# A change to a kernel

A Trainium2 kernel in raw Bass. Each change is traced through the code before it is run; then its result is given, and at the end why.

## The inputs

From the reference program:

~~~python
D_MODEL = 1024
BATCH = 1
SEQ = 1024
DEPTH = 2
DEC_BATCH = 8
DEC_SEQ = 4
PAST_LEN = 1024
PAGE_SIZE = 128
HEAD_DIM = 128
N_MEM = 256
ML_HEADS = 4
ML_W = ML_HEADS * HEAD_DIM
ML_CHUNK = 128
GM_GROUPS = 4
GM_GW = 128
GM_W = GM_GROUPS * GM_GW
GM_CHUNK = 128
AT_HEADS = 8
AT_KV_HEADS = 2
AT_W = AT_HEADS * HEAD_DIM
KV_W = AT_KV_HEADS * HEAD_DIM
IDX_HEADS = 8
IDX_DIM = 64
TOPK_MAX = 256
Q_BLOCK = 128
XA_HEADS = 4
XA_W = XA_HEADS * HEAD_DIM
ROPE_THETA = 500000.0
ROPE_FRAC = 4
NORM_EPS = 1e-6
N_EVEN = (DEPTH + 1) // 2
N_ODD = DEPTH // 2
EVEN_SPLITS = (ML_W, ML_W, ML_W, ML_W, ML_HEADS, ML_HEADS, ML_W,
               GM_W, GM_W, GM_W,
               XA_W, XA_W)
ODD_SPLITS = (AT_W, KV_W, KV_W, AT_W,
              IDX_HEADS * IDX_DIM, IDX_HEADS, IDX_DIM,
              XA_W, XA_W)
EVEN_IN = sum(EVEN_SPLITS)
ODD_IN = sum(ODD_SPLITS)
EVEN_OUT = ML_W + GM_W + XA_W
ODD_OUT = AT_W + XA_W
kernel_name = 'hybrid_mlstm_gmlp_dsa_decoder_step'
~~~

The reference program's inputs, by name, type and shape:

~~~text
x_prompt: float32 [1, 1024, 1024]
x_sample: float32 [8, 4, 1024]
state_mlstm_C: float32 [1, 8, 4, 128, 128]
state_mlstm_n: float32 [1, 8, 4, 128]
state_mlstm_m: float32 [1, 8, 4]
cache_attn_k: float32 [1, 80, 128, 2, 128]
cache_attn_v: float32 [1, 80, 128, 2, 128]
cache_idx_k: float32 [1, 80, 128, 64]
cache_mem_k: float32 [2, 8, 256, 4, 128]
cache_mem_v: float32 [2, 8, 256, 4, 128]
page_table: int32 [8, 8]
mem_prompt: float32 [1, 256, 1024]
norm_even: float32 [1, 1024]
w_in_even: float32 [1, 1024, 5128]
b_if_even: float32 [1, 8]
mlstm_hnorm: float32 [1, 512]
gmlp_ln_g: float32 [1, 512]
gmlp_ln_b: float32 [1, 512]
gmlp_w: float32 [1, 4, 128, 128]
gmlp_b: float32 [1, 4, 128]
w_out_even: float32 [1, 1536, 1024]
norm_odd: float32 [1, 1024]
w_in_odd: float32 [1, 1024, 4168]
attn_qn: float32 [1, 128]
attn_kn: float32 [1, 128]
w_out_odd: float32 [1, 1536, 1024]
w_mem_kv: float32 [2, 1024, 1024]
mem_qn: float32 [2, 128]
mem_kn: float32 [2, 128]
~~~

## The kernel

This version passes the check below. Parts that the changes do not touch are left out, as marked.

~~~python
import concourse.bass as bass
from concourse import mybir
from contextlib import ExitStack
import numpy as np
F32 = mybir.dt.float32
F32R = mybir.dt.float32r
ALU = mybir.AluOpType
ACT = mybir.ActivationFunctionType
AX = mybir.AxisListType
P = 128
D = 1024
KC = D // P
SEQ = 1024
NB, NT = 8, 4
SMP = NB * NT
TOK = SEQ + SMP
# ... lines 17 to 20 left out
MC = MEM // P
QH, KVH = 8, 2
IH, ID = 8, 64
PAGES = 8
# ... lines 25 to 30 left out
CW = 512
# ... lines 32 to 38 left out
class Stage:
# ... lines 40 to 49 left out
    def sem(self, name, n=None):
        if n is not None:
            return [self.sem(f"{name}{i}") for i in range(n)]
        sem = self.ctx.enter_context(self.nc.semaphore(f"{self.name}_{name}"))
        self.nums.append(sem.num)
        return sem
# ... lines 56 to 80 left out
        self.eng, self.sem, self.base, self.n, self.per = eng, sem, 0, 0, 0
# ... lines 82 to 87 left out
def split(dve, link, x, hi, lo):
    link(dve.tensor_copy(hi, x))
    return dve.tensor_tensor(lo, x, hi, ALU.subtract)
def products(pe, out, terms):
    last = len(terms) - 1
# ... lines 93 to 95 left out
        ins = pe.matmul(out, xl, wh, start=False, stop=(k == last))
# ... lines 97 to 148 left out
def normed_transpose(nc, c, name, x_of, gamma):
    with Stage(nc, name) as s:
# ... lines 151 to 156 left out
        x_in, gam_in = s.sem("x_in", 2), s.sem("gamma_in")
# ... lines 158 to 161 left out
        def _(sp):
            sp.dma_start(gam[:, :], gamma.to_broadcast([P, D])).then_inc(gam_in, 16)
            def load(t, u, n, rows):
                sp.wait_ge(xt, t + 1)
                sp.dma_start(x[u][0:rows, :], x_of(t, rows)).then_inc(x_in[u], 16)
            each_tile(sp, load)
        @block.scalar
        def _(act):
            def squares(t, u, n, rows):
                act.wait_ge(x_in[u], n * 16)
# ... lines 172 to 176 left out
        def _(pool):
# ... lines 178 to 180 left out
            pool.dma_start(c.w_small[:, :, :], c.w_small_from).then_inc(c.small_in, 16)
            def rstds(t, u, n, rows):
                v, r = ssq[0:rows, u:u + 1], rstd[0:rows, u:u + 1]
                pool.wait_ge(sq, t + 1)
                link.at(t * 2)
                link(nc.gpsimd.tensor_tensor(v, v, c.inv_d[0:rows, 0:1], ALU.mult))
                link(nc.gpsimd.tensor_tensor(v, v, c.eps[0:rows, 0:1], ALU.add))
                nc.gpsimd.tensor_tensor(r, v, c.half[0:rows, 0:1], ALU.pow).then_inc(rs, 1)
# ... lines 189 to 221 left out
def projection_memory(c, L, w, small):
    c.xh, c.xl = (L.sb(n, [P, KC, TOK], F32R) for n in ("xT_hi", "xT_lo"))
    c.w_small, c.small_in = L.sb("w_small", [P, KC, small.shape[-1]]), L.pool_sem("small_in")
    c.w_small_from = small
    c.w, c.wraw, c.w_in = w, [L.sb(f"w{u}", [P, KC, CW]) for u in range(2)], L.pool_sem("w_in", 2)
# ... lines 227 to 229 left out
def project(nc, c, name, h, runs):
    RING, PER = 6, 2 * (TILES + 1)
    with Stage(nc, name) as s:
# ... lines 233 to 238 left out
        stored = s.sem("stored", RING)
# ... lines 240 to 271 left out
        def _(pe):
            pe.sem_inc(mm, PER)
            def tiles(i, funcs):
                for u, t, r, b, rows in order():
# ... lines 276 to 279 left out
                    products(nc.tensor, ps[b][0:rows, :],
                             [((c.xh[:, k, to], c.xl[:, k, to]), (wh[u][:, k, :], wl[u][:, k, :]))
                              for k in range(KC)]).then_inc(mm, 1)
            pairs(pe, tiles)
        @block.scalar
        def _(act):
            act.sem_inc(ev, RING)
            for r in range(RING):
                act.sem_inc(stored[r], 16)
            def evacuate(i, funcs):
                for u, t, r, b, rows in order():
                    act.wait_ge(mm, i * PER + PER + r + 1)
                    act.wait_ge(stored[b], (i * (PER // RING) + r // RING + 1) * 16)
# ... lines 293 to 295 left out
        def _(sp):
            def store(i, funcs):
                for u, t, r, b, rows in order():
                    sp.wait_ge(ev, i * PER + RING + r + 1)
# ... lines 300 to 302 left out
            for r in range(RING):
                sp.wait_ge(stored[r], (sum(n for n, _ in runs) * (PER // RING) + 1) * 16)
def project_gates(nc, c):
    with Stage(nc, "gates") as s:
# ... lines 307 to 309 left out
        N = TOK // 3
# ... lines 311 to 314 left out
        def _(dve):
            nc.vector.memset(w[:, :, :], 0.0).then_inc(laid, 1)
            dve.wait_ge(laid, 1)
            dve.wait_ge(c.small_in, 16)
            nc.vector.tensor_copy(w[:, :, 0:NH], c.w_small[:, :, 0:NH]).then_inc(laid, 1)
            nc.vector.tensor_copy(w[:, :, 32:32 + NH], c.w_small[:, :, NH:2 * NH]).then_inc(laid, 1)
            dve.wait_ge(laid, 3)
            split(nc.vector, Link(dve, chain), w[:, :, :], wh[:, :, :], wl[:, :, :]).then_inc(laid, 1)
# ... lines 323 to 327 left out
        def _(pe):
            pe.wait_ge(laid, 4)
            for j in range(3):
                to = slice(j * N, j * N + N)
                products(nc.tensor, ps[j][0:36, 0:N],
                         [((wh[:, k, :], wl[:, k, :]), (c.xh[:, k, to], c.xl[:, k, to]))
                          for k in range(KC)]).then_inc(mm, 1)
# ... lines 335 to 367 left out
def memory_keys(nc, c, a, o):
    with Stage(nc, "memkv") as s:
        mem = s.sb("mem", [P, MC, D])
# ... lines 371 to 373 left out
        qn = s.sb("qn", [P, 2])
# ... lines 375 to 386 left out
        def _(sp):
            sp.dma_start(mem[:, :, :], a["mem_prompt"][0].rearrange("(m p) d -> p m d", p=P)).then_inc(mem_in, 16)
# ... lines 389 to 391 left out
            sp.dma_start(kn[:, :, :], a["mem_kn"].unsqueeze(0).broadcast_to([P, 2, HD])).then_inc(gam_in, 16)
            sp.dma_start(qn[:, :], a["mem_qn"].rearrange("l d -> d l")).then_inc(gam_in, 16)
# ... lines 394 to 427 left out
        def _(act):
# ... lines 429 to 440 left out
            for j in range(4):
                l, m = j // 2, j % 2
                act.wait_ge(kt, j + 1)
                nc.scalar.activation(c.keysT[l][:, :, P * m:P * m + P], heads(pt[j][:, :]), ACT.Copy,
                                     scale=qn[:, l:l + 1]).then_inc(kte, 1)
# ... lines 446 to 470 left out
def memory_attention(nc, c, a, layer, h, cq, cg, y, cy):
    with Stage(nc, f"memattn{layer}") as s:
# ... lines 473 to 485 left out
        qn = s.sb("qn", [P, 1])
# ... lines 487 to 494 left out
        k_in, v_in, n_in = s.pool_sem("ck_in"), s.pool_sem("cv_in"), s.pool_sem("qn_in")
# ... lines 496 to 536 left out
        def _(pool):
            pool.dma_start(qn[:, :], a["mem_qn"][layer].unsqueeze(1)).then_inc(n_in, 16)
            link = Link(pool, pc)
            nc.gpsimd.memset(eps[:, :], EPS * HD)
            def rstds(t, u, n, rows=P):
                link.at(t)
                pool.wait_ge(q_in[u], n * 16)
                pool.wait_ge(red, t + 1)
                nc.gpsimd.tensor_tensor(sq[0:rows, :], xq[u][0:rows, :], xq[u][0:rows, :], ALU.mult)\
                    .then_inc(squ, 1)
                pool.wait_ge(red, t + 2)
                v = ssq[u][0:rows, :]
                link(nc.gpsimd.tensor_tensor(v, v, eps[0:rows, :], ALU.add))
                nc.gpsimd.tensor_tensor(v, v, c.half[0:rows, 0:NH], ALU.pow).then_inc(rs, 1)
            def cached(b):
                for to, cache, sem in ((ck, "cache_mem_k", k_in), (cv, "cache_mem_v", v_in)):
                    src = a[cache][layer, bass.ds(b, 1)].rearrange("o (m p) h d -> p (o m) (h d)", p=P)
                    pool.dma_start(to[:, bass.ds(b, 1)].rearrange("p o m n -> p (o m) n"), src).then_inc(sem, 16)
# ... lines 555 to 562 left out
        def _(pe):
            def queries(t, u, n):
# ... lines 565 to 650 left out
        def _(act):
# ... lines 652 to 681 left out
            for b in range(NB):
                act.wait_ge(ktr, 2 * b + 1)
                nc.scalar.activation(ckT[:, b, :, 0:P], heads(psP[:, 0:512]), ACT.Copy, scale=qn[:, 0:1]).then_inc(kca, 1)
# ... lines 685 to 741 left out
def mlstm(nc, c, a, o):
    T = TILES
    with Stage(nc, "mlstm") as s:
        li, lf, f, m, b, av, M, negM = (s.sb(n, [NH, TOK]) for n in ("li", "lf", "f", "m", "b", "a", "M", "negM"))
        keep = s.sb("keep", [NH, SEQ])
        bias = s.sb("bias", [P, 1])
        before, last, fade = (s.sb(n, [NH, 16]) for n in ("m_before", "M_last", "fade"))
# ... lines 749 to 754 left out
        qT, kT, Z, Pt = ([s.sb(f"{n}{u}", [P, CW]) for u in range(2)] for n in ("qT", "kT", "z", "pt"))
# ... lines 756 to 779 left out
        x_in, gt_in, stored, outs = s.sem("qkv_in", 2), s.sem("gates_in", 2), s.sem("stored", 2), s.sem("outs")
# ... lines 781 to 791 left out
        def smp(ap):
# ... lines 793 to 796 left out
        def _(sp):
            for r in stored:
                sp.sem_inc(r, 16)
            sp.dma_start(bias[0:NH, :], a["b_if_even"][0, 0:NH].unsqueeze(1)).then_inc(par_in, 16)
            sp.dma_start(bias[32:32 + NH, :], a["b_if_even"][0, NH:2 * NH].unsqueeze(1)).then_inc(par_in, 16)
            sp.dma_start(before[:, NB:2 * NB], a["state_mlstm_m"][0].rearrange("b h -> h b")).then_inc(m0_in, 16)
            sp.dma_start(hg[:, :], a["mlstm_hnorm"].broadcast_to([P, CW])).then_inc(hg_in, 16)
            def load(t, u, rows=P, first=False):
# ... lines 805 to 807 left out
                sp.dma_start(q[u][0:rows, :], c.h_even[r, E_Q:E_Q + CW]).then_inc(x_in[u], 16)
                sp.dma_start(k[u][0:rows, :], c.h_even[r, E_K:E_K + CW]).then_inc(x_in[u], 16)
                sp.dma_start(v[u][0:rows, :, 0:HD], heads(c.h_even[r, E_V:E_V + CW])).then_inc(x_in[u], 16)
# ... lines 811 to 833 left out
            sp.dma_start(o[4][0, 0].unsqueeze(1), m[:, SEQ - 1:SEQ]).then_inc(outs, 16)
            sp.dma_start(o[7][0].rearrange("b h -> h b"), smp(m)[:, :, NT - 1]).then_inc(outs, 16)
# ... lines 836 to 869 left out
        def _(pe):
# ... lines 871 to 880 left out
            nc.tensor.transpose(psN[:, 0:32], n0[:, :], c.ident[0:32, 0:32]).then_inc(n0t, 1)
            def turned(t, u, n, rows=P):
                pe.wait_ge(x_in[u], n * 48)
# ... lines 884 to 958 left out
            nc.tensor.transpose(psI[0:NB * NH, 0:HD], C0[:, :, HD], c.ident[:, :]).then_inc(fin, 1)
        @block.scalar
        def _(act):
# ... lines 962 to 965 left out
            nc.scalar.activation(f[:, :], f[:, :], ACT.Ln, bias=1.0).then_inc(e2, 1)
# ... lines 967 to 1001 left out
        def _(dve):
# ... lines 1003 to 1121 left out
            qn = psI[0:SMP, 512:512 + NH * NB].rearrange("p (h b) -> p h b", h=NH)
            s4 = sq[0:SMP, 0:NH * NB].rearrange("p (h b) -> p h b", h=NH)
            V.tensor_tensor(s4, qn, bc(c.of_seq[0:SMP, :], 1, NH), ALU.mult).then_inc(qnm, 1)
# ... lines 1125 to 1149 left out
def gmlp(nc, c, a, o):
    T = TILES
    with Stage(nc, "gmlp") as s:
# ... lines 1153 to 1204 left out
        def _(pool):
            pool.sem_inc(yd, 2)
            pool.wait_ge(w_in, 64)
            def norm(t, u, n, rows):
# ... lines 1209 to 1220 left out
        def _(dve):
# ... lines 1222 to 1226 left out
            def norm(t, u, n, rows):
# ... lines 1228 to 1278 left out
def out_project(nc, c, name, y, x_of, to_of, own_loads=False):
    T, YC, H = TILES, OUT_CHUNKS, 2
    with Stage(nc, name) as s:
# ... lines 1282 to 1288 left out
        y_in, x_in, stored = s.sem("y_in", 2), s.sem("x_in", 2), s.sem("stored", 2)
# ... lines 1290 to 1299 left out
        def _(sp):
            for r in stored:
                sp.sem_inc(r, 16)
            def load(t, u, n, rows):
# ... lines 1304 to 1306 left out
                sp.dma_start(x[u][0:rows, :], x_of(t, rows)).then_inc(x_in[u], 16)
# ... lines 1308 to 1368 left out
        def _(dve):
# ... lines 1370 to 1378 left out
            def sums(t, u, n, rows=P):
                dve.wait_ge(mm, t + 3)
                dve.wait_ge(x_in[u], n * 16)
                nc.vector.tensor_tensor(x[u][0:rows, :], psO[u][0:rows, :], x[u][0:rows, :], ALU.add).then_inc(add, 1)
            for j in range(OUT_PIECES):
                dve.wait_ge(c.wo_in[j % 2], (j // 2 + 1) * 16)
                rows3 = slice(OUT_ROWS * j, OUT_ROWS * (j + 1))
                split(nc.vector, link, c.wo[j % 2][:, :, :], wh[:, rows3, :], wl[:, rows3, :]).then_inc(pieces, 1)
# ... lines 1387 to 1397 left out
def index_memory(c, L):
    c.bias = L.sb("bias", [P, bias_at(TILES)])
    c.bias_smp = L.sb("bias_smp", [P, PAST + NT])
    c.wi = L.sb("wi", [P, TILES + 1, IH])
    c.page_ids = L.sb("pages", [1, NB * PAGES], mybir.dt.int32)
    c.ids_in = L.pool_sem("table_in")
def follow(plan, dense, **streams):
    for s, names in enumerate(plan):
        if s:
            dense(s - 1)
        for name in names:
            next(streams[name])
def idle():
    while True:
        yield
def front_plan():
    UNITS = 8 * (TILES + 1)
    plan = [[] for _ in range(UNITS + 1)]
    plan[0] = ["norm"] * 3
    for s in range(1, 8):
        plan[s].append("norm")
    for s in range(2, 12):
        plan[s].append("prep")
    for s in range(12, 16):
        plan[s] += ["smp"] * 2
    plan[16].append("smp")
# ... lines 1424 to 1442 stand in the diff
    COL = {i: j for j, i in enumerate(BY_ACT + BY_DVE)}
    NA, NC = len(BY_ACT), len(COL) + 1
    LAST = NC - 1
    ROUNDS = 32
    width = lambda i: (i + 1) * P
    rows_at = lambda i: c.bias[:, bias_at(i):bias_at(i + 1)]
    bit = lambda k: 1 << (30 - k)
    idx = lambda i, h: IH * (i - FIRST) + h
    PARTS = [(i, range(IH)) for i in (2, 3, 4)] + [(i, range(h, h + 4)) for i in (5, 6, 7) for h in (0, 4)]
    rows_in = lambda t: P if t < TILES else SMP
    cols_in = lambda t: slice(P * t, P * t + rows_in(t))
    plan = front_plan()
    with Stage(nc, "front") as s:
        xh, xl = (s.sb(n, [P, KC, TOK], F32R) for n in ("xT_hi", "xT_lo"))
        wh, wl = (s.sb(n, [P, RING, CW], F32R) for n in ("w_hi", "w_lo"))
        raw = [s.sb(f"w{u}", [P, CW]) for u in range(RAW)]
        st = [s.sb(f"st{r}", [P, CW]) for r in range(ST)]
        ri = s.sb("rope", [P, T1, 2, ID // 8])
        S = s.sb("scratch", [P, 5120])
        Q = s.sb("index_rows", [P, 5 * TOK])
        BF = mybir.dt.bfloat16
        x = [S[:, D * u:D * u + D] for u in range(2)]
        gam, junk = S[:, 2048:3072], S[:, 3072:3584].bitcast(BF)
        ik = [S[:, 3584 + 640 * u:4224 + 640 * u] for u in range(2)]
        ssq, rstd = s.sb("ssq", [P, 2]), s.sb("rstd", [P, 2])
        tmi = s.sb("tmi", [P, 4, IH + 1, ID // 8])
        w_small = c.bias_smp[:, 0:KC * WK].rearrange("p (k n) -> p k n", k=KC)
        wk = [t[:, RING - 2:RING, :].rearrange("p r n -> p (r n)")[:, 0:KC * WK].rearrange("p (k n) -> p k n", k=KC)
# ... lines 1471 to 1478 stand in the diff
        tmp = S[:, 3208:3272].rearrange("p (j n) -> p j n", j=2)
        wr, ok = s.sb("w_rows", [P, 2]), s.sb("ok", [SMP, NT])
        smp = c.bias_smp[0:SMP, 0:N]
        eq, cum = Q[:, 0:N], Q[:, N:2 * N]
        FLAGS = Q[:, 0:2640].bitcast(BF)
        FLAG_AT = {7: 0, 6: 1024, 5: 1920, 4: 2688, 3: 3328, 2: 3840}
# ... lines 1485 to 1491 left out
        pr = S[:, 0:1024]
        prT = S[:, 1024:2048].rearrange("p (j q) -> p j q", j=NH * MC)
        sq = S[:, 2048:2560]
        qT = S[:, 2560:3072].rearrange("p (h q) -> p h q", h=NH)
        xq = [S[:, 3584 + 512 * u:4096 + 512 * u] for u in range(2)]
        gx = [S[:, 3072:3584], S[:, 4608:5120]]
        ckT = S[:, 1024:2048].rearrange("p (h m) -> p h m", h=NH)
        qTs = S[:, 2560:2688].rearrange("p (h q) -> p h q", h=NH)
        prTs = S[:, 2688:2944].rearrange("p (j q) -> p j q", j=NH * MC)
        oT = S[:, 2944:3072].rearrange("p (h q) -> p h q", h=NH)
        qTm = S[:, 4096:5120].rearrange("p (h b q) -> p h b q", h=NH, b=NB)
        cc = [Q[:, 2640 + 1024 * u:3664 + 1024 * u].rearrange("p (m n) -> p m n", m=MC) for u in range(2)]
        mss, mx, tot = ([s.sb(f"{n}{u}", [P, NH]) for u in range(2)] for n in ("mem_rstd", "mem_max", "mem_total"))
        qn, eps = s.sb("qn", [P, 1]), s.sb("mem_eps", [P, NH])
        psD = [s.ps(f"acc{u}") for u in range(2)]
        psA = s.ps("a", 1024)
        psB, psC = s.ps("b", 1024), s.ps("c", 1024)
        psX = [psB, psC]
        w_in, split_d, freed, mm, ev_a, ev_v, tanhs, stored = (
            s.sem("w_in", RAW), s.sem("weights_split"), s.sem("slices_free"), s.sem("products"), s.sem("evacuated_by_act"),
            s.sem("evacuated_by_dve"), s.sem("tanhs"), s.sem("stored", ST))
        x_in, gam_in, small_in, wk_d, wkd, rope_in = (s.sem("x_in", 2), s.sem("gamma_in"), s.sem("small_in"),
                                                      s.sem("wk_split"), s.sem("wk_summed"), s.sem("rope_in"))
        sqd, rsd, xn, xt, xe, pch, dch = (s.sem(n) for n in ("ssq", "rstd_made", "xn", "transposed", "xT_split",
# ... lines 1516 to 1523 stand in the diff
            "candidates", "counts_by_act", "counts_by_dve", "signed", "edges", "counts_over", "left_out", "bias"))
        q_in, g_in, ystored = s.sem("q_in", 2), s.sem("gate_in", 2), s.sem("y_stored", 2)
        squ, red, rs, qt, qe, sc, nm, ex, pt, pa, pd, od, yd, rcp, qn_in, pch2 = (s.sem(n) for n in (
            "mem_squares", "mem_sums", "mem_rstd_made", "mem_q_transposed", "mem_qT_copied", "mem_scores", "mem_neg_max",
            "mem_exps", "mem_p_transposed", "mem_pT_by_act", "mem_pT_by_dve", "mem_mixed", "mem_y", "mem_reciprocals",
            "qn_in", "pool_chain_mem"))
# ... lines 1530 to 1537 left out
        def stored_by(n):
            m = n - T1
            return stored[m % ST], 16 * (m // ST + 1)
        unit_of = lambda chunk, t: T1 * chunk + t
        def cached_scores(g):
            return (psB, psA)[g // 2][0:SMP, 512 * (g % 2):512 * (g % 2) + MEM]
# ... lines 1544 to 1557 stand in the diff
                        sp.wait_ge(xt, t + 1)
                        sp.dma_start(x[t % 2][0:rows_in(t + 2), :], c.x1[cols_in(t + 2), :]).then_inc(x_in[t % 2], 16)
                    yield
            def stores_prep():
                yield
                for t in range(T1):
# ... lines 1564 to 1589 stand in the diff
            def load_q(t):
                if t >= 2:
                    sp.wait_ge(qt, t - 1)
                    sp.wait_ge(squ, t - 1)
                sp.wait_ge(*stored_by(unit_of(1, t)))
                sp.dma_start(xq[t % 2][0:rows_in(t), :], c.h_odd[cols_in(t), O_XQ:O_XQ + CW]).then_inc(q_in[t % 2], 16)
            def load_g(t):
# ... lines 1597 to 1599 left out
                sp.dma_start(gx[t % 2][0:rows_in(t), :], c.h_odd[cols_in(t), O_GX:O_GX + CW]).then_inc(g_in[t % 2], 16)
            def store_y(t):
                sp.wait_ge(yd, t + 1)
                sp.dma_start(c.y_odd[cols_in(t), 1024:1024 + CW], gx[t % 2][0:rows_in(t), :]).then_inc(ystored[t % 2], 16)
            def loads_mem():
                sp.wait_ge(icp, 2 * T1)
                sp.wait_ge(ikst[0], 16 * 5)
                sp.wait_ge(ikst[1], 16 * 4)
                load_q(0)
                load_q(1)
                sp.wait_ge(xsr2, 2)
# ... lines 1611 to 1623 left out
            def load_c(n):
                b = n % NB
                if n == 0:
                    sp.wait_ge(xs, idx(B - 1, IH - 1) + 1)
                if n >= 2:
                    sp.wait_ge(*((ktr, 2 * (n - 1)) if n < NB + 2 else (vmix, n - NB - 1)))
                src = a["cache_mem_k" if n < NB else "cache_mem_v"][1, b].rearrange("(m p) h d -> p m (h d)", p=P)
                sp.dma_start(cc[n % 2], src).then_inc(cc_in[n % 2], 16)
# ... lines 1632 to 1649 left out
            def dense(n):
                if n >= T1:
# ... lines 1652 to 1654 left out
                    sp.dma_start(c.h_odd[cols_in(t), CW * ORDER[chunk][0]:CW * ORDER[chunk][0] + CW], st[m % ST][0:rows_in(t), :])\
                        .then_inc(stored[m % ST], 16)
            follow(plan, dense, norm=loads_norm(), prep=stores_prep(), smp=loads_smp(), index=idle(), find=idle(),
                   mem=loads_mem(), cached=loads_cached())
# ... lines 1659 to 1663 left out
        def _(pool):
            G = nc.gpsimd
            link, link2 = Link(pool, pch), Link(pool, pch2)
            def load_w(q):
                if q >= RAW:
                    pool.wait_ge(split_d, q - RAW + 1)
                chunk, k = divmod(q, KC)
                pool.dma_start(raw[q % RAW][:, :], a["w_odd"][ORDER[chunk][0], :, CW * k:CW * k + CW]).then_inc(w_in[q % RAW], 16)
            def dense(n):
                chunk, t = divmod(n, T1)
                if chunk + 1 < len(ORDER):
                    q = KC * (chunk + 1)
                    if n == 0:
                        for k in range(RAW):
# ... lines 1678 to 1686 left out
            def rstds():
                for q in range(RAW):
                    load_w(q)
                G.memset(eps[:, :], EPS * HD)
                for t in range(T1):
                    rows = rows_in(t)
                    v, r = ssq[0:rows, t % 2:t % 2 + 1], rstd[0:rows, t % 2:t % 2 + 1]
                    pool.wait_ge(sqd, t + 1)
# ... lines 1695 to 1701 stand in the diff
                yield
            def rotates():
                for t in range(T1):
                    rows, u = rows_in(t), t % 2
                    pool.wait_ge(*evacuated(t))
                    pool.wait_ge(wkd, t + 1)
                    pool.wait_ge(rope_in, 32)
                    v = ik[u][0:rows, 0:(IH + 1) * ID].rearrange("p (h d) -> p h d", d=ID)
                    rotate(G, link, v, ID // 8, ri[:, t], tmi, rows, IH + 1)
# ... lines 1711 to 1717 stand in the diff
                    if i:
                        G.memset(c.bias[:, bias_at(i):bias_at(i) + i * P], 0.0).then_inc(low, 1)
                    G.tensor_copy(c.bias[:, bias_at(i) + i * P:bias_at(i + 1)], c.neg_qk[:, :]).then_inc(low, 1)
                pool.wait_ge(low, 3)
                for _ in PARTS:
                    yield
            def norm_q(t):
                u, rows = t % 2, rows_in(t)
                pool.wait_ge(xsr2, 2)
# ... lines 1727 to 1729 left out
                G.tensor_tensor(sq[0:rows, :], xq[u][0:rows, :], xq[u][0:rows, :], ALU.mult).then_inc(squ, 1)
                pool.wait_ge(red, t + 1)
                v = mss[u][0:rows, :]
                link2(G.tensor_tensor(v, v, eps[0:rows, :], ALU.add))
                G.tensor_tensor(v, v, c.half[0:rows, 0:NH], ALU.pow).then_inc(rs, 1)
            def squares_mem():
                norm_q(0)
                yield
                yield
                for j in range(TILES):
                    if j + 1 < TILES:
                        norm_q(j + 1)
                    yield
                    yield
            def squares_cached():
# ... lines 1745 to 1751 stand in the diff
            T = nc.tensor
            def dense(n):
                chunk, t = divmod(n, T1)
                rows, to, out = rows_in(t), cols_in(t), psD[n % 2]
                if n >= 2:
# ... lines 1757 to 1759 left out
                if chunk == 0:
# ... lines 1761 to 1763 left out
                    if t == 0:
                        pe.wait_ge(wk_d, 1)
                    extra = psA[0:rows, 512 * (t % 2):512 * (t % 2) + WK]
                for k in range(KC):
                    q = KC * chunk + k
                    r = q % RING
                    if t == 0:
                        pe.wait_ge(split_d, q + 1)
                    if chunk == 0:
                        T.matmul(extra, xh[:, k, to], wk[0][:, k, :], start=(k == 0), stop=False)
                        T.matmul(extra, xh[:, k, to], wk[1][:, k, :], start=False, stop=False)
                        T.matmul(extra, xl[:, k, to], wk[0][:, k, :], start=False, stop=(k == KC - 1))
                    T.matmul(out[0:rows, :], xh[:, k, to], wh[:, r, :], start=(k == 0), stop=False, skip_group_check=True)
                    T.matmul(out[0:rows, :], xh[:, k, to], wl[:, r, :], start=False, stop=False, skip_group_check=True)
                    ins = T.matmul(out[0:rows, :], xl[:, k, to], wh[:, r, :], start=False, stop=(k == KC - 1),
# ... lines 1779 to 1793 left out
            def preps():
                yield
                for t in range(T1):
# ... lines 1797 to 1800 left out
                    I = c.ident[0:rows, 0:rows]
                    for h in range(IH // 2):
                        T.transpose(psC[:, P * h:P * h + rows], ik[u][0:rows, P * h:P * h + P], I)
                    T.transpose(psC[:, 512:512 + rows], ik[u][0:rows, IH * ID:(IH + 2) * ID], I).then_inc(ikt, 1)
                    yield
            def smps():
                pe.wait_ge(wkd, T1)
                for b in range(NB + 1):
                    u = b % 2
                    if b:
                        v = 1 - u
                        pe.wait_ge(ica, b)
                        pe.wait_ge(icd, b)
                        if b == 1:
                            pe.wait_ge(qd, 1)
                            pe.wait_ge(xe, 2 * T1)
                            pe.wait_ge(icp, 2 * T1)
                        for j in range(2):
                            e = slice(ID * j, ID * j + ID)
                            for k in range(2):
                                ins = T.matmul(psX[j][:, 512 * k:512 * k + 512], qim[e, b - 1, :], kT[v][e, 512 * k:512 * k + 512],
# ... lines 1822 to 1830 stand in the diff
                            e = slice(ID * j, ID * j + ID)
                            ins = T.matmul(psA[:, 512 * j:512 * j + SMP], qs[e, :], kiT[e, SEQ:TOK], start=True, stop=True)
                        ins.then_inc(inw, 1)
                    yield
                pe.wait_ge(xrd, 6)
                for k in (0, 512):
                    for j in range(2):
                        T.matmul(psA[0:SMP, k:k + 512], c.tok_of[:, :], xr[j][:, k:k + 512], start=(j == 0), stop=(j == 1))
                for j in range(2):
                    ins = T.matmul(psB[0:SMP, 0:NT], c.tok_of[:, :], xr[j][:, PAST:N], start=(j == 0), stop=(j == 1))
                ins.then_inc(xsum, 1)
                yield
            def indexes():
                pe.wait_ge(xsr2, 2)
                for i, hs in PARTS:
                    for h in hs:
                        at = ID * (h % 2)
                        if idx(i, h) >= 2:
                            pe.wait_ge(xr_d, idx(i, h) - 1)
                        for k in range(0, width(i), 512):
                            m = min(512, width(i) - k)
                            ins = T.matmul(psX[h % 2][:, k:k + m], qiT[at:at + ID, h // 2, P * i:P * i + P],
                                           kiT[at:at + ID, k:k + m], start=True, stop=True)
                        ins.then_inc(xs, 1)
                    yield
            def queries(t):
# ... lines 1857 to 1890 left out
            def mems():
                pe.wait_ge(xsr2, 2)
# ... lines 1893 to 1957 left out
        def _(act):
            A = nc.scalar.activation
            def dense(n):
# ... lines 1961 to 1969 left out
                if m >= ST:
                    act.wait_ge(*stored_by(n - ST))
                if by_dve(n):
                    A(st[m % ST][0:rows, :], psD[n % 2][0:rows, :], ACT.Tanh).then_inc(tanhs, 1)
                else:
                    A(st[m % ST][0:rows, :], psD[n % 2][0:rows, :], ACT.Copy).then_inc(ev_a, 1)
            def squares():
                for t in range(T1):
                    u, rows = t % 2, rows_in(t)
                    act.wait_ge(x_in[u], 16 * (t // 2 + 1))
# ... lines 1980 to 1986 left out
            def copies():
                yield
                for t in range(T1):
                    rows, to = rows_in(t), cols_in(t)
                    act.wait_ge(ikt, t + 1)
                    A(qiT[:, :, to], heads(psC[:, 0:512])[:, :, 0:rows], ACT.Copy).then_inc(icp, 1)
                    A(kiT[:, to], psC[:, 512:512 + rows], ACT.Copy).then_inc(icp, 1)
                    yield
            def smps():
                for b in range(NB):
                    u = b % 2
# ... lines 1998 to 2003 stand in the diff
                for j in range(2):
                    A(xr[j][:, 0:PAST], psX[j][:, :], ACT.Relu, scale=ID ** -0.5).then_inc(xsr, 1)
                for j in range(2):
                    A(tmp[:, j, :], psA[:, 512 * j:512 * j + SMP], ACT.Relu, scale=ID ** -0.5).then_inc(xsr, 1)
                yield
                yield
            def relus():
                for i, hs in PARTS:
                    for h in hs:
# ... lines 2013 to 2015 left out
                        A(xr[h % 2][:, 0:width(i)], psX[h % 2][:, 0:width(i)], ACT.Relu, scale=ID ** -0.5).then_inc(xr_d, 1)
                    yield
            def finds():
                for k in range(ROUNDS):
                    act.wait_ge(cd, k + 1)
                    for i in BY_ACT:
                        j = COL[i]
                        A(flags_at(i), rows_at(i), ACT.Sign, bias=cand[:, j:j + 1], scale=-1.0, accum_out=cnt[:, j:j + 1]).then_inc(ca, 1)
# ... lines 2024 to 2049 left out
            def front(t):
# ... lines 2051 to 2054 left out
                if t < TILES:
                    A(qT, heads(psA[:, 0:512]), ACT.Copy).then_inc(qe, 1)
                else:
                    A(qTs, heads(psA[:, 0:NH * SMP]), ACT.Copy).then_inc(qe, 1)
            def exps(t):
# ... lines 2060 to 2063 left out
                for g in range(NH):
                    ins = A(pr[0:rows, MEM * g:MEM * g + MEM], psB[:, MEM * g:MEM * g + MEM] if t < TILES else cached_scores(g), ACT.Exp,
                            bias=mx[u][0:rows, g:g + 1], scale=mss[u][0:rows, g:g + 1], accum_out=tot[u][0:rows, g:g + 1])
# ... lines 2067 to 2085 left out
            def cacheds():
                front(TILES)
                yield
                act.wait_ge(qn_in, 16)
                for b in range(NB):
# ... lines 2091 to 2093 left out
                    A(ckT[:, :, 0:P], heads(psC[:, 0:512]), ACT.Copy, scale=qn[:, 0:1]).then_inc(kca, 1)
# ... lines 2095 to 2104 left out
                A(oT, heads(psA[:, 512:512 + NH * SMP]), ACT.Copy).then_inc(oc, 1)
# ... lines 2106 to 2110 left out
        def _(dve):
            V = nc.vector
            link = Link(dve, dch)
            def slice_w(q):
                chunk, r, from_ = q // KC, q % RING, raw[q % RAW]
                dve.wait_ge(w_in[q % RAW], 16 * (q // RAW + 1))
                if q >= RING:
                    was, k = divmod(q - RING, KC)
                    if k < KC // 2:
                        dve.wait_ge(freed, KC // 2 * was + k + 1)
                    else:
                        dve.wait_ge(mm, T1 * (was + 1))
                if ORDER[chunk][1]:
                    link(V.tensor_scalar(wh[:, r, :], from_[:, :], 0.5, None, ALU.mult))
                    V.scalar_tensor_tensor(wl[:, r, :], from_[:, :], 0.5, wh[:, r, :], ALU.mult, ALU.subtract).then_inc(split_d, 1)
                else:
                    split(V, link, from_[:, :], wh[:, r, :], wl[:, r, :]).then_inc(split_d, 1)
            def dense(n):
                chunk, t = divmod(n, T1)
                rows = rows_in(t)
                if chunk + 1 < len(ORDER):
                    q = KC * (chunk + 1)
                    if 2 <= t < (6 if chunk else 4):
                        slice_w(q + t - 2)
                    if t == T1 - 1:
                        if chunk == 0:
                            dve.wait_ge(mm, T1)
                            slice_w(q + 2)
                            slice_w(q + 3)
                        for k in range(KC // 2, KC):
                            slice_w(q + k)
                if chunk == 0:
                    dve.wait_ge(mm, n + 1)
                    at = 512 * (t % 2)
                    link(V.tensor_copy(c.wi[0:rows, t, :], psA[0:rows, at:at + IH]))
                    if t >= 2:
                        dve.wait_ge(ikst[t % 2], 16 * (t // 2))
                        dve.wait_ge(ikt, t - 1)
                    V.tensor_copy(ik[t % 2][0:rows, IH * ID:(IH + 1) * ID], psA[0:rows, at + IH:at + WK]).then_inc(wkd, 1)
                if by_dve(n):
                    m = n - T1
                    dve.wait_ge(tanhs, evacuated(n)[1])
# ... lines 2153 to 2160 stand in the diff
                    V.scalar_tensor_tensor(v[0:rows, :], v[0:rows, :], rstd[0:rows, t % 2:t % 2 + 1], gam[0:rows, :],
# ... lines 2162 to 2168 stand in the diff
                    dve.wait_ge(xt, t + 1)
                    for h in range(2):
                        k4 = slice(4 * h, 4 * h + 4)
                        split(V, link, heads(psB[:, 512 * h:512 * h + 512])[:, :, 0:rows_in(t)],
# ... lines 2173 to 2178 stand in the diff
                dve.wait_ge(xt, T1)
                link(V.tensor_scalar(c.wi[:, 0:TILES, :], c.wi[:, 0:TILES, :], IH ** -0.5, None, ALU.mult))
                link(V.tensor_scalar(c.wi[0:SMP, TILES, :], c.wi[0:SMP, TILES, :], IH ** -0.5, None, ALU.mult))
                link(V.tensor_copy(qs.rearrange("p (g t) -> p g t", g=4), qiT[:, :, SEQ:TOK]))
                for b in range(NB):
                    ins = V.tensor_tensor(qim[:, b, :].rearrange("p (g t) -> p g t", g=4),
                                          qs.rearrange("p (g t) -> p g t", g=4), bc(c.seq_cols[:, b, :], 1, 4), ALU.mult)
                ins.then_inc(qd, 1)
                for g in range(4):
                    link(V.tensor_copy(wr[SMP * g:SMP * g + SMP, :], c.wi[0:SMP, TILES, 2 * g:2 * g + 2]))
                link(V.tensor_reduce(ok[:, :], c.causal_smp[:, :].rearrange("p (b j) -> p j b", j=NT), AX.X, ALU.add))
                for b in range(NB):
                    u = b % 2
# ... lines 2192 to 2197 stand in the diff
                for j in range(2):
                    V.tensor_scalar(xr[j][:, 0:PAST], xr[j][:, 0:PAST], wr[:, j:j + 1], None, ALU.mult).then_inc(xrd, 1)
                    link(V.tensor_scalar(tmp[:, j, :], tmp[:, j, :], wr[:, j:j + 1], None, ALU.mult))
                    t = tmp[:, j, :].rearrange("p (b j) -> p b j", j=NT)
                    V.tensor_tensor(t, t, bc(c.of_seq[:, :], 2, NT), ALU.mult).then_inc(xrd, 1)
                    dve.wait_ge(xrd, 3 * j + 2)
                    V.tensor_reduce(xr[j][:, PAST:N], tmp[:, j, :].rearrange("p (b j) -> p j b", j=NT), AX.X, ALU.add).then_inc(xrd, 1)
                yield
                dve.wait_ge(xsum, 1)
                V.tensor_copy(smp[:, 0:PAST], psA[0:SMP, :]).then_inc(xsr2, 1)
                V.tensor_copy(smp[:, PAST:N], psB[0:SMP, 0:NT]).then_inc(xsr2, 1)
                dve.wait_ge(xsr2, 2)
                link(V.tensor_tensor(smp[:, PAST:N], smp[:, PAST:N], ok[:, :], ALU.mult))
                link(V.tensor_scalar(ok[:, :], ok[:, :], 1.0, -CUT, ALU.subtract, ALU.mult))
                link(V.tensor_tensor(smp[:, PAST:N], smp[:, PAST:N], ok[:, :], ALU.add))
# ... lines 2213 to 2386 left out
            def cacheds():
# ... lines 2388 to 2394 left out
                dve.wait_ge(qn_in, 16)
                yield
                for b in range(NB):
# ... lines 2398 to 2400 left out
                    V.tensor_scalar(ckT[:, :, P:2 * P], heads(psC[:, 512:1024]), qn[:, 0:1], None, ALU.mult).then_inc(kcd, 1)
# ... lines 2402 to 2416 left out
                V.tensor_tensor(gx[0][0:SMP, :], psA[0:SMP, 0:512], gx[0][0:SMP, :], ALU.mult).then_inc(yd, 1)
# ... lines 2418 to 2422 left out
    c.kT = L.sb("kT", [P, KVH, TOK])
# ... lines 2424 to 2429 left out
def load_pages(sp, c, a, b, cache, to, sem):
    n_pool = a[cache].shape[1]
    for p in range(PAGES):
        at = PAGES * b + p
        page = sp.value_load(c.page_ids[0:1, at:at + 1], min_val=0, max_val=n_pool - 1)
        src = a[cache][0, bass.ds(page, 1)]
        src = src.rearrange("o s d -> (o s) d") if len(src.shape) == 3 else src.rearrange("o s h d -> (o s) (h d)")
        sp.dma_start(to[:, p, :], src).then_inc(sem, 16)
def sparse_prepare(nc, c, a, o):
    T, QK, H10 = TILES, (QH + KVH) * HD, QH + KVH
    B = 4
    with Stage(nc, "prep") as s:
# ... lines 2442 to 2455 left out
        def _(sp):
            for r in stored:
                sp.sem_inc(r, 32)
            sp.dma_start(gam[:, 0:QH, :], a["attn_qn"].unsqueeze(0).broadcast_to([P, QH, HD])).then_inc(gam_in, 16)
            sp.dma_start(gam[:, QH:H10, :], a["attn_kn"].unsqueeze(0).broadcast_to([P, KVH, HD])).then_inc(gam_in, 16)
# ... lines 2461 to 2471 left out
        def _(act):
# ... lines 2473 to 2478 left out
            def copies(t, u, n, rows=P):
# ... lines 2480 to 2493 left out
                nc.scalar.activation(c.kT[:, :, to], heads(ps[u % 2][:, 1024:1280], 2)[:, :, 0:rows], ACT.Copy).then_inc(ev, 1)
# ... lines 2495 to 2509 left out
        def _(pool):
            G = nc.gpsimd
            def rstds(t, u, n, rows=P):
                pool.wait_ge(red, t + 2)
                q = ssq[u][0:rows, :]
                G.tensor_tensor(q, q, c.half[0:rows, 0:H10], ALU.pow).then_inc(rs, 1)
            def weigh(t, u, n, rows=P):
                x = qk[u][0:rows, :]
                pool.wait_ge(sc, t + 1)
                G.tensor_tensor(heads(x, H10), heads(x, H10), gam[0:rows], ALU.mult).then_inc(gd, 1)
# ... lines 2520 to 2560 left out
def rotate(eng, link, x, half, table, tmp, rows, n):
    cos, sin = (bc(table[0:rows, j, :], 1, n) for j in range(2))
    x1, x2 = x[:, :, 0:half], x[:, :, half:2 * half]
# ... lines 2564 to 2570 left out
def sparse_prompt(nc, c, a):
    B = TILES
    SC = HD ** -0.5
    with Stage(nc, "sparse_p") as s:
# ... lines 2575 to 2588 left out
        def blocks(attend):
            for i in range(B):
                attend(i, (i + 1) * P)
# ... lines 2592 to 2681 left out
def sparse_sample(nc, c, a):
    SC = HD ** -0.5
    N = PAST + NT
    with Stage(nc, "sparse_s") as s:
# ... lines 2686 to 2689 left out
        kT = [s.sb(f"kT{u}", [P, 1024]) for u in range(2)]
# ... lines 2691 to 2705 left out
        qd, ktr, kca, ssd, biased, ngd, exd, pnd, ptr, pte, pnt, od, yd, dch = (s.sem(n) for n in (
# ... lines 2707 to 2736 left out
        def _(pe):
            T = nc.tensor
            pe.wait_ge(qd, 1)
            for b in range(NB):
                u = b % 2
                pe.wait_ge(kp_in[u], (b // 2 + 1) * PAGES * 16)
# ... lines 2743 to 2772 left out
            for b in range(NB):
                u = b % 6
                pe.wait_ge(vp_in[u], (b // 6 + 1) * PAGES * 16)
# ... lines 2776 to 2785 left out
        def _(act):
            A = nc.scalar.activation
            for g in range(KVH * NB):
# ... lines 2789 to 2792 left out
                for k in range(2):
                    A(kT[n][:, 512 * k:512 * k + 512], psT[n][:, 512 * k:512 * k + 512], ACT.Copy).then_inc(kca, 1)
# ... lines 2795 to 2812 left out
        def _(dve):
# ... lines 2814 to 2822 left out
            ins.then_inc(qd, 1)
# ... lines 2824 to 2854 left out
def decoder(nc, a, o, stop=99):
    c = Names()
    with Stage(nc, "all") as st, nc.allow_non_contiguous_dma(reason="columns of a few hundred elements"):
        c.ident = st.sb("ident", [P, P])
# ... lines 2859 to 2875 left out
        c.x1 = nc.dram_tensor("x1", [TOK, D], F32).ap()
# ... lines 2877 to 2880 left out
        def x1(t, rows):
# ... lines 2882 to 2973 left out
~~~

## The check

Each version is built for the chip and then run in the instruction-level simulator with its race detector on. The run must end, and the outputs must be finite and agree with the reference within bounds. A version can fail by a data race, a semaphore race, a deadlock, NaN or inf, wrong values, a read of memory that it has not written, or a refusal by the build. The simulator fills memory that was never written with NaN and refuses most reads of bytes that still belong to an earlier tile. The race detector takes semaphore waits and drains, with what follows from them, as order. Queue order serves between TensorE's matmuls and transposes, except in the row-tile case below; on another engine it does not order a compute instruction's write after an earlier compute instruction's read, whatever the distance. It also counts as data races, when nothing orders them, two engines on one PSUM bank and 32-partition quadrant, reads included; two matmuls from different row tiles of one tiling mode into one bank and quadrant; and two Pool instructions in which different Q7 cores both read or both write the same 16 partitions, the cores being counted from each operand's start partition. A wait on an engine's compute instruction covers its earlier compute instructions. Most reads of SBUF or PSUM bytes last written under another tensor's name are refused, padding included.

## Change 1, to the kernel above

~~~diff
--- before.py
+++ after.py
@@ -1424,19 +1424,15 @@
     plan[17].append("smp")
     for n, s in enumerate(range(18, 27)):
         plan[s].append("index")
-    for s in range(27, 59):
-        plan[s].append("find")
-    for s in range(59, 69):
-        plan[s].append("find")
-    for s in range(27, 45):
-        plan[s].append("mem")
-    for s in range(45, 61):
-        plan[s].append("cached")
+    for n, s in enumerate(range(27, 45)):
+        plan[s] += ["mem"] + ["find"] * (1 + n % 2)
+    for n, s in enumerate(range(45, 61)):
+        plan[s] += ["cached", "find"] if n < 15 else ["cached"]
     return plan
 def layer1_front(nc, c, a, o):
     T1, B, FIRST, K, N = TILES + 1, TILES, TOPK // P, TOPK, PAST + NT
     ORDER = ((3, False), (4, False), (7, True), (0, False), (1, False), (2, False), (5, True), (6, True))
-    WK, RING, RAW, ST = IH + ID, 12, 4, 3
+    WK, RING, RAW, ST, PAGED = IH + ID, 12, 4, 3, 3
     UNITS = len(ORDER) * T1
     BLOCKS = range(FIRST, B)
     BY_ACT, BY_DVE = (7, 6, 5, 4), (3, 2)
@@ -1471,8 +1467,9 @@
               for t in (wh, wl)]
         qiT = Q[:, 0:4 * TOK].rearrange("p (g t) -> p g t", g=4)
         kiT = Q[:, 4 * TOK:5 * TOK]
-        ip = [c.bias[:, 1024 * u:1024 * u + 1024].rearrange("p (g d) -> p g d", g=PAGES) for u in range(2)]
-        kT = [c.bias[:, 2048 + 1024 * u:3072 + 1024 * u] for u in range(2)]
+        ip = [c.bias[:, 512 * u:512 * u + 512].rearrange("p (g d) -> p g d", g=PAGES) for u in range(PAGED)]
+        twin = [c.bias[:, 1536 + 1024 * u:2560 + 1024 * u].rearrange("p (g d) -> p g d", g=PAGES) for u in range(2)]
+        kT = [c.bias[:, 3584:4608], S[:, 3584:4608]]
         xr = [S[:, N * j:N * j + N] for j in range(2)]
         qim = S[:, 2056:3080].rearrange("p (b q) -> p b q", b=NB)
         qs = S[:, 3080:3208]
@@ -1516,8 +1513,8 @@
                                                              "pool_chain", "dve_chain"))
         rid, ikt, icp = (s.sem(n) for n in ("index_rotated", "index_transposed", "index_copied"))
         ikst = s.sem("idx_k_stored", 2)
-        ip_in, qd, itr, ica, icd, ixs, inw, xsr, xrd, xsum, xsr2 = [s.sem("ip_in", 2)] + [s.sem(n) for n in (
-            "queries", "ip_transposed", "ipT_by_act", "ipT_by_dve", "index_scores", "index_new", "relus_read",
+        ip_in, twice, qd, itr, ica, icd, ixs, inw, xsr, xrd, xsum, xsr2 = [s.sem("ip_in", PAGED)] + [s.sem(n) for n in (
+            "ip_twice", "queries", "ip_transposed", "ipT_by_act", "ipT_by_dve", "index_scores", "index_new", "relus_read",
             "weighted", "index_sums", "index_sums_read")]
         xs, xr_d, xa, low = (s.sem(n) for n in ("prompt_scores", "prompt_relus", "prompt_added", "first_blocks"))
         cd, ca, cn, signed, edged, overs, nsd, bd = (s.sem(n) for n in (
@@ -1544,14 +1541,14 @@
         @block.sync
         def _(sp):
             def loads_norm():
+                sp.dma_start(x[0], c.x1[cols_in(0), :]).then_inc(x_in[0], 16)
                 sp.dma_start(gam, a["norm_odd"].to_broadcast([P, D])).then_inc(gam_in, 16)
-                for t in range(2):
-                    sp.dma_start(x[t], c.x1[cols_in(t), :]).then_inc(x_in[t], 16)
+                sp.dma_start(x[1], c.x1[cols_in(1), :]).then_inc(x_in[1], 16)
                 sp.dma_start(w_small, a["w_wk"]).then_inc(small_in, 16)
+                sp.dma_start(c.page_ids[:, :], a["page_table"].rearrange("b p -> (b p)").unsqueeze(0)).then_inc(c.ids_in, 16)
+                sp.dma_start(qn[:, :], a["mem_qn"][1].unsqueeze(1)).then_inc(qn_in, 16)
                 sp.dma_start(ri[:, 0:TILES], a["rope_idx"][0:SEQ].rearrange("(t p) j d -> p t j d", p=P)).then_inc(rope_in, 16)
                 sp.dma_start(ri[0:SMP, TILES], a["rope_idx"][SEQ:TOK]).then_inc(rope_in, 16)
-                sp.dma_start(c.page_ids[:, :], a["page_table"].rearrange("b p -> (b p)").unsqueeze(0)).then_inc(c.ids_in, 16)
-                sp.dma_start(qn[:, :], a["mem_qn"][1].unsqueeze(1)).then_inc(qn_in, 16)
                 yield
                 for t in range(T1):
                     if t + 2 < T1:
@@ -1564,26 +1561,23 @@
                     sp.wait_ge(rid, t + 1)
                     to = o[11][0, 0, cols_in(t)] if t < TILES else o[14][0].rearrange("b t d -> (b t) d")
                     sp.dma_start(to, ik[t % 2][0:rows_in(t), IH * ID:(IH + 1) * ID]).then_inc(ikst[t % 2], 16)
-                    if t == 0:
+                    if 3 <= t < 3 + PAGED:
                         sp.wait_ge(c.ids_in, 16)
-                        pages(0)
-                    if t == 4:
-                        pages(1)
+                        pages(t - 3)
                     yield
             def pages(b):
-                if b >= 2:
-                    sp.wait_ge(itr, b - 1)
+                if b >= PAGED:
+                    sp.wait_ge(twice, b - PAGED + 1)
                 n_pool = a["cache_idx_k"].shape[1]
                 for p in range(PAGES):
                     at = PAGES * b + p
                     page = sp.value_load(c.page_ids[0:1, at:at + 1], min_val=0, max_val=n_pool - 1)
                     src = a["cache_idx_k"][0, bass.ds(page, 1)].rearrange("o s d -> (o s) d")
-                    for j in range(2):
-                        sp.dma_start(ip[b % 2][:, p, ID * j:ID * j + ID], src).then_inc(ip_in[b % 2], 16)
+                    sp.dma_start(ip[b % PAGED][:, p, :], src).then_inc(ip_in[b % PAGED], 16)
             def loads_smp():
                 for b in range(NB):
-                    if b + 2 < NB:
-                        pages(b + 2)
+                    if b + PAGED < NB:
+                        pages(b + PAGED)
                     yield
                 yield
                 yield
@@ -1695,7 +1689,7 @@
                     link(G.tensor_tensor(v, v, c.inv_d[0:rows, 0:1], ALU.mult))
                     link(G.tensor_tensor(v, v, c.eps[0:rows, 0:1], ALU.add))
                     G.tensor_tensor(r, v, c.half[0:rows, 0:1], ALU.pow).then_inc(rsd, 1)
-                    if t == 0:
+                    if t == 1:
                         for q in range(RAW, KC):
                             load_w(q)
                     yield
@@ -1711,7 +1705,22 @@
                     k = ik[u][0:rows, IH * ID:(IH + 1) * ID]
                     G.tensor_tensor(ik[u][0:rows, (IH + 1) * ID:], k, c.one[0:rows, :].broadcast_to([rows, ID]), ALU.mult).then_inc(rid, 1)
                     yield
-                yield
+                double(0)
+                double(1)
+                yield
+            def double(b):
+                pool.wait_ge(ip_in[b % PAGED], (b // PAGED + 1) * PAGES * 16)
+                if b >= 2:
+                    pool.wait_ge(itr, b - 1)
+                for j in range(2):
+                    ins = G.tensor_copy(twin[b % 2][:, :, ID * j:ID * j + ID], ip[b % PAGED])
+                ins.then_inc(twice, 1)
+            def doubles():
+                for b in range(2, NB):
+                    double(b)
+                    yield
+                while True:
+                    yield
             def blocks():
                 pool.wait_ge(xs, 1)
                 for i in range(FIRST):
@@ -1745,7 +1754,7 @@
                 norm_q(TILES)
                 while True:
                     yield
-            follow(plan, dense, norm=rstds(), prep=rotates(), smp=idle(), index=blocks(), find=idle(), mem=squares_mem(),
+            follow(plan, dense, norm=rstds(), prep=rotates(), smp=doubles(), index=blocks(), find=idle(), mem=squares_mem(),
                    cached=squares_cached())
         @block.tensor
         def _(pe):
@@ -1822,9 +1831,9 @@
                                                start=(b == 1), stop=(b == NB), skip_group_check=True)
                         ins.then_inc(ixs, 1)
                     if b < NB:
-                        pe.wait_ge(ip_in[u], (b // 2 + 1) * 2 * PAGES * 16)
+                        pe.wait_ge(twice, b + 1)
                         for p in range(PAGES):
-                            ins = T.transpose(psA[:, P * p:P * p + P], ip[u][:, p, :], c.ident[:, :])
+                            ins = T.transpose(psA[:, P * p:P * p + P], twin[u][:, p, :], c.ident[:, :])
                         ins.then_inc(itr, 1)
                     else:
                         for j in range(2):
@@ -1998,6 +2007,9 @@
                     act.wait_ge(itr, b + 1)
                     if b >= 2:
                         act.wait_ge(ixs, b - 1)
+                    if b == 1:
+                        act.wait_ge(ikst[0], 16 * 5)
+                        act.wait_ge(ikst[1], 16 * 4)
                     A(kT[u][:, 0:512], psA[:, 0:512], ACT.Copy).then_inc(ica, 1)
                     yield
                 act.wait_ge(inw, 1)
@@ -2153,8 +2165,6 @@
                     v = st[m % ST][0:rows, :]
                     V.scalar_tensor_tensor(v, v, 1.0, psD[n % 2][0:rows, :], ALU.add, ALU.mult).then_inc(ev_v, 1)
             def norms():
-                dve.wait_ge(small_in, 16)
-                split(V, link, w_small, wk[0], wk[1]).then_inc(wk_d, 1)
                 def scale(t):
                     rows, v = rows_in(t), x[t % 2]
                     dve.wait_ge(rsd, t + 1)
@@ -2162,7 +2172,7 @@
                                            ALU.mult, ALU.mult).then_inc(xn, 1)
                 dve.wait_ge(gam_in, 16)
                 scale(0)
-                for q in range(KC):
+                for q in range(KC // 2):
                     slice_w(q)
                 yield
                 for t in range(T1):
@@ -2173,6 +2183,11 @@
                               xh[:, k4, cols_in(t)], xl[:, k4, cols_in(t)]).then_inc(xe, 1)
                     if t + 1 < T1:
                         scale(t + 1)
+                    if t == 0:
+                        dve.wait_ge(small_in, 16)
+                        split(V, link, w_small, wk[0], wk[1]).then_inc(wk_d, 1)
+                        for q in range(KC // 2, KC):
+                            slice_w(q)
                     yield
             def smps():
                 dve.wait_ge(icp, 2 * T1)
@@ -2192,6 +2207,9 @@
                     dve.wait_ge(itr, b + 1)
                     if b >= 2:
                         dve.wait_ge(ixs, b - 1)
+                    if b == 1:
+                        dve.wait_ge(ikst[0], 16 * 5)
+                        dve.wait_ge(ikst[1], 16 * 4)
                     V.tensor_copy(kT[u][:, 512:1024], psA[:, 512:1024]).then_inc(icd, 1)
                     yield
                 dve.wait_ge(xsr, 4)
~~~

### Trace

1. Hunks in order.
 - `front_plan`: `mem` over steps 27 to 44 with one or two `find`, `cached` over 45 to 60 with one `find` up to step 59.
 - `PAGED = 3`; `ip` becomes three 512-column slots of `c.bias`, `twin` two 1024-column slots, `kT[1]` moves to `S[:, 3584:4608]`.
 - Semaphores: `ip_in` has three, `twice` is new.
 - `loads_norm` reorders DMAs; `stores_prep` calls `pages(t - 3)` at t = 3, 4, 5; `pages` issues one DMA per page and waits on `twice`.
 - Pool: `load_w(4..7)` moves from t = 0 to t = 1; `double` and `doubles` are new.
 - PE transposes `twin` after `twice`.
 - ACT and DVE wait on `ikst` at b = 1.
 - DVE: the `wk` split and slices 4 to 7 move to t = 0 of the loop.

2. Do the `find` counts agree? Before: 32 + 10 = 42. After: 18 + 9 = 27 over the `mem` steps, plus 15, gives 42. `mem` stays 18 and `cached` stays 16, on the same steps. No generator is advanced a different number of times.

3. Can the new interleaving stall? `follow` gives every engine the same order of items. ACT's round k waits `cd` k + 1, made in DVE's `find` stream, which shares the order. A dependency on an earlier item cannot close a cycle; one on the same item has to be traced inside the item. The last ten finds now run at steps 50 to 59 beside `cached`, where formerly they ran at 59 to 68. Their DVE code is left out. The printed scratch `eq, cum = Q[:, 0:2056]` and `FLAGS` (`Q[:, 0:2640]`) end where `cc` starts, at 2640. No printed overlap is found; some risk remains in the unseen part.

4. Layout of `c.bias`. Blocks 0 to 7 are 128 to 1024 wide, and `blocks()` writes blocks 0 and 1 too, so the layout totals 36 × 128 = 4608 columns. `ip` takes 0:1536, `twin` 1536:3584, `kT[0]` 3584:4608. These are disjoint and end exactly at 4608. The views are 8 × 64 for `ip` and 8 × 128 for `twin`.

5. Startup. DVE's first item does `scale(0)` and slices 0 to 3, with `split_d` reaching 4. Pool does t = 0, then t = 1 (`rsd` 2), then `load_w(4..7)` waiting `split_d` 1 to 4. DVE t = 0 waits `xt` 1, splits x, calls `scale(1)` (`rsd` 2, issued before those loads), waits `small_in`, splits `wk`, then slices 4 to 7 with `w_in` at 32. Is there a cycle? `xt` 1 needs only `xn` 1, and Pool's loads need only the first four slices, so none. PE's first product comes at step 1 with `wk_d` 1 and `split_d` waits, and all of these are produced in step 0. `wk` sits in slots 10 and 11, untouched by slices 0 to 7; slices 10 and 11 come after `dve.wait_ge(mm, T1)`.

6. Did moving Pool's loads drop an order on `rstd`? At t = 1 Pool writes column 1, first use. At t = 2 it rewrites column 0, by which point `split_d` ≥ 4 has been waited, and that covers DVE's `scale(0)` read. The order is retained.

7. `pages` and `ip_in`. One call raises `ip_in[b % 3]` by 8 × 16 = 128. `double(0)` waits 128; `double(3)` waits 256; `double(6)` waits 384; `double(7)` waits 384 on slot 1 after b = 1, 4, 7. `pages(3)` waits `twice` 1, issued after Pool passed the 128 wait and both copies, so neither a semaphore race nor a write over a pending read appears. `page_ids` is covered by `c.ids_in` 16.

8. Pool's schedule. `rotates` gives nine yields, then doubles 0 and 1 on the tenth `prep` item at step 11. `doubles` gives b = 2, 3 at step 12, 4, 5 at 13, 6, 7 at 14, then idles. `stores_prep` reaches t = 5 at step 8, so slots 0 to 2 are filled before.

9. Trips by hand. Step 12: PE b = 0 needs `twice` 1 and sets `itr` 1; b = 1 needs `twice` 2, `ica` 1, `icd` 1 and sets `itr` 2. Pool `double(2)` needs `itr` 1; `double(3)` needs `itr` 2 and `pages(3)`, which SP issues at step 12 after `twice` 1. Step 13: SP `pages(5)` needs `twice` 3 and `pages(6)` `twice` 4, both from Pool's step 12; `double(4)` and `double(5)` need `itr` 3 and 4 from PE's b = 2, 3. Step 14: `pages(7)` needs `twice` 5; `double(7)` needs `itr` 6, PE's b = 5. PE's b = 7 at step 15 needs `twice` 8. Each wait points to an earlier or the same item.

10. Could a blocked Pool starve weight slices? DVE units 11 to 14 need slices 16 to 19. Pool's loader in the middle chunks is left out; `load_w(16)` needs only `split_d` 13, reached in DVE's `dense(8)`, so loading ahead is possible. Slices 20 to 23 are used at unit 17, after the doubles. Nothing printed shows a cycle.

11. `twin`. `double(2)` overwrites slot 0 after `itr` 1, PE's completed reads. Both halves, columns 0:64 and 64:128 of each page, are written before `twice` rises on the second copy. The copies are SBUF to SBUF on Pool, all from partition 0, so each core keeps its own partitions.

12. `kT[1]` now lies over `ik[0]` (3584:4224) and `ik[1]` (4224:4864). Readers of `ik` are PE transposes, SP's stores and Pool. ACT's last `copies` waited `ikt` 9; DVE waited `icp` 18, which follows it. Both wait `ikst[0]` 80 (t = 0, 2, 4, 6, 8) and `ikst[1]` 64 at b = 1, and those stores follow `rid`. Later rewrites at b = 3, 5, 7 wait `ixs` 2, 4, 6. `xr`, `qim`, `qs` and `tmp` all end by 3272.

13. Next user of those bytes: `load_q(0)` writes `S[:, 3584:4096]`. Its own waits, `icp`, `ikst` and unit 9 stored, do not cover PE's b = 8 read of `kT[1]`. It is issued at step 27, after SP's store of unit 26. The wait before that store is left out, but it stores `st`, which ACT fills from `psD` after products that follow `smps` on PE's queue. A correct wait for that evacuation covers the read, since a wait on PE's instruction covers its earlier ones.

14. Reuse of `c.bias`: Pool's `blocks()` waits `xs` 1, issued by PE after `xsr2` 2, hence after all doubles, transposes and `kT[0]` reads. DVE's rows come after scores as well.

15. Weighing: no certain fault is found. The riskiest access is `kT[1]` in `S`, closed at its start by the `ikst` waits at b = 1 and at its end by SP's step order through unit 26. Remaining doubt lies in unseen find-tail buffers and the unseen loader. The forecast is a pass.

Verdict before the run: it passes the check (chance of passing: 77 in 100).

### Result

The version passed the check. It also gave the right result on a Trainium2 chip.

## Why change 1 passed

A near version failed with a data race:

~~~text
RaceCondition: Single-core race (core 0)
WRITE(front_scratch) without proper synchronization with prior op READ(front_scratch) that updates front_idx_k_stored0 to 80, but this WRITE only waited on front_idx_k_stored0 >= 64 since its last clear or decrement (1 increments before that are not counted). The prior op is SDMA packets on HWDGE queue of SP (qSPDynamicHW) engines 0,1,2,3,4,5,6,7,8,9,10,11,12,13,14,15 (#304 on engine 0).
[cut]
~~~

From that version to this one:

~~~diff
--- before.py
+++ after.py
@@ -2008,4 +2008,7 @@
                     if b >= 2:
                         act.wait_ge(ixs, b - 1)
+                    if b == 1:
+                        act.wait_ge(ikst[0], 16 * 5)
+                        act.wait_ge(ikst[1], 16 * 4)
                     A(kT[u][:, 0:512], psA[:, 0:512], ACT.Copy).then_inc(ica, 1)
                     yield
@@ -2205,4 +2208,7 @@
                     if b >= 2:
                         dve.wait_ge(ixs, b - 1)
+                    if b == 1:
+                        dve.wait_ge(ikst[0], 16 * 5)
+                        dve.wait_ge(ikst[1], 16 * 4)
                     V.tensor_copy(kT[u][:, 512:1024], psA[:, 512:1024]).then_inc(icd, 1)
                     yield
~~~

The easiest place to break is `kT[1]`, moved to `S[:, 3584:4608]`. `ik[0]` occupies 3584:4224, and SP stores its key columns, S 4096:4160, to DRAM. The sample block's store (t = 8) is the fifth on `ikst[0]` and takes it to 80.

Without the added lines, DVE's latest wait on that semaphore is in `dense(8)`: `dve.wait_ge(ikst[t % 2], 16 * (t // 2))`, which is 64. The near version's message gives exactly these values: a READ of `front_scratch` that updates the semaphore to 80, and a WRITE that only waited for 64. It does not name the writer. It is likely `V.tensor_copy(kT[u][:, 512:1024], ...)` at b = 1, which writes S 4096:4608. ACT's half, 3584:4096, misses the stored columns.

`icp` at 18 orders the PE transposes, not the store DMA, which reads the same bytes independently. `dve.wait_ge(ikst[0], 16 * 5)` closes the pair. By address the `ikst[1]` waits cover no stored bytes, since `ik[1]`'s key is at 4736:4800. Dropping them alone is not run.

The deciding rule, from the DMA skill page and the message, is that only the full completion count shows that a DMA has finished. In the kernel before, `kT` lay in `c.bias`, so no such overlap existed.

The trace in hindsight. The forecast was right. Step 12 decided it: it found `kT[1]` over `ik`, listed SP's stores among the readers, and closed the case with counts of 80 and 64. It did not narrow the hazard to S 4096:4160 or name DVE's earlier wait of 64. Steps 3, 10 and 13 rested on left-out lines: the find buffers, Pool's middle loader, and the wait before SP's unit 26 store. Step 4's total also relies on the unprinted `bias_at`. The pass settles for the simulator that no fault arose from these, and the chip result was right as well.

To carry over. When a buffer is moved over bytes that a DMA store reads, recount the store's semaphore through its last trip and check that each engine writing those bytes waits for that full value, itself or through a wait that follows from another engine's wait for it; waits on compute readers, or one trip short, do not cover it.
